# A change to a kernel

A Trainium2 kernel in raw Bass. Each change is traced through the code before it is run; then its result is given, and at the end why.

## The inputs

From the reference program:

~~~python
D_MODEL = 1024
BATCH = 1
SEQ = 512
DEPTH = 1
CHUNK = 64
Q_BLOCK = 128
SB_HEADS = 8
SB_HEAD_DIM = 64
SB_WIDTH = SB_HEADS * SB_HEAD_DIM
GLA_HEADS = 4
GLA_KEY_WIDTH = D_MODEL // 2
GLA_VALUE_WIDTH = D_MODEL
GLA_DK = GLA_KEY_WIDTH // GLA_HEADS
GLA_DV = GLA_VALUE_WIDTH // GLA_HEADS
GLA_GATE_RANK = 16
GLA_GATE_TAU = 16.0
D_FF = 4 * D_MODEL
EPS = 1e-6
SPLIT_SIZES = (SB_WIDTH, SB_WIDTH, SB_WIDTH,
               GLA_KEY_WIDTH, GLA_KEY_WIDTH, GLA_VALUE_WIDTH, GLA_VALUE_WIDTH, GLA_GATE_RANK,
               D_MODEL, D_MODEL)
D_IN = 3 * SB_WIDTH + 2 * GLA_KEY_WIDTH + 2 * GLA_VALUE_WIDTH + GLA_GATE_RANK + 2 * D_MODEL
DEPTH_2 = 2
N_MIXERS = 2
HEAD_DIM = 64
V_DIM = 2 * HEAD_DIM
N_HEADS = D_MODEL // V_DIM
QK_WIDTH = N_HEADS * 2 * HEAD_DIM
V_WIDTH = N_HEADS * V_DIM
ROT_DIM = HEAD_DIM // 4
ROPE_THETA = 500000.0
CONV_WIDTH = 3
CONV_DIM = D_MODEL
D_FF_2 = 4 * D_MODEL
N_ATTN = (DEPTH_2 + 1) // 2
N_CONV = DEPTH_2 // 2
def setup_inputs(seed=0):
    out = dict(first_inputs(seed))
    for name, value in second_inputs(seed + 1).items():
        if name != "x":
            out[name + "_2"] = value
    return out
def setup_inputs(seed=0):
    import zlib
    import numpy as np
    out = dict(_drawn_inputs(seed))
    spreads = {}
    factors = {'norm_mix': 2.86,
     'b_gate_up': 3.639,
     'gla_norm': 21.0,
     'norm_mlp': 25.29,
     'attn_lambda_q2_2': 8.0,
     'attn_lambda_k2_2': 7.622,
     'attn_subln_g_2': 11.337,
     'norm_mlp_pre_2': 2.909,
     'norm_mlp_post_2': 3.159,
     'attn_lambda_q1_2': 64.0,
     'attn_lambda_k1_2': 8.0,
     'norm_mixer_post_2': 2.866}
    for name, (base, spread) in spreads.items():
        noise = np.random.default_rng([zlib.crc32(name.encode()), seed]).standard_normal(out[name].shape)
        drawn = base * np.exp(spread * noise) if base else spread * noise
        out[name] = __import__('jax').numpy.asarray(drawn.astype(out[name].dtype))
    for name, factor in factors.items():
        out[name] = (out[name] * factor).astype(out[name].dtype)
    return out
~~~

## The kernel

This version passes the check below. Parts that the changes do not touch are left out, as marked.

~~~python
from contextlib import ExitStack
import numpy as np
import concourse.bass as bass
from concourse import mybir
F32 = mybir.dt.float32
F32R = mybir.dt.float32r
BF16 = mybir.dt.bfloat16
U8 = mybir.dt.uint8
ALU = mybir.AluOpType
ACT = mybir.ActivationFunctionType
AX = mybir.AxisListType
P = 128
SEQ = 512
D = 1024
TT = SEQ // P
KT = D // P
# ... lines 17 to 21 left out
GLA_HEADS, GLA_DK, GLA_DV, GLA_RANK, GLA_TAU = 4, 128, 256, 16, 16.0
# ... lines 23 to 25 left out
N_GAINS = 2 + 1 + GLA_HEADS + 3 * KT
# ... lines 27 to 32 left out
C_GQ, C_GK, C_GV, C_GOUT, C_LOW = 1536, 2048, 2560, 3584, 4608
# ... lines 34 to 63 left out
def shape_constants():
# ... lines 65 to 75 left out
    for base in (0, DIFF_DIM):
        for part, sign in ((0, -1.0), (half, 1.0)):
            cos[base + part:base + part + half] = np.cos(ang)
            sin[base + part:base + part + half] = sign * np.sin(ang)
# ... lines 80 to 87 left out
def build(nc, w, out):
    ph, n_quads, n_blocks = plan()
    ctx = ExitStack()
    with ctx:
# ... lines 92 to 96 left out
        def sem(name):
            sems[name] = ctx.enter_context(nc.semaphore(name))
            return sems[name]
        x_r = twin("x_r", [P, TT * D], F32R)
        x_tm = sb("x_tm", [P, TT, D])
        a_hi = sb("a_hi", [P, KT, SEQ], F32R)
        a_lo = sb("a_lo", [P, KT, SEQ], F32R)
        h_hi_f = twin("h_hi_f", [P, KT * SEQ], F32)
        h_hi = sb("h_hi", [P, KT, SEQ], F32R)
        h_lo_f = twin("h_lo_f", [P, KT * SEQ], F32)
        h_lo = sb("h_lo", [P, KT, SEQ], F32R)
# ... lines 108 to 110 left out
        y_r = twin("y_r", [P, TT * D], F32R)
# ... lines 112 to 121 left out
        causal_b = sb("causal_b", [P, P], BF16)
        strict_b = sb("strict_b", [P, P], BF16)
        gains = sb("gains", [P, N_GAINS + 1])
        b_gate = gains[:, 3:7]
        convw = gains[:, 7:31].rearrange("p (a b) -> p a b", a=3)
        small = sb("small", [P, 256])
        stat = sb("stat", [P, 7, DIFF_HEADS * TT])
        ps = ctx.enter_context(nc.psum_tensor("ps", [P, 8, 512], F32))
        psf = ps[:].rearrange("p b n -> p (b n)")
        xf = x_tm[:].rearrange("p a b -> p (a b)")
        yf = y_tm[:].rearrange("p a b -> p (a b)")
        hhf = h_hi[:].rearrange("p a b -> p (a b)")
        hlf = h_lo[:].rearrange("p a b -> p (a b)")
        qkf = qk[:].rearrange("p a b -> p (a b)")
        y_fm = yf.rearrange("p (a b) -> p a b", a=KT)
        ident = consts[:, K_ID:K_ID + P]
# ... lines 138 to 146 stand in the diff
        gain_rows = tmp[:, P:2 * P]
        tmp4 = tmp.rearrange("p (a b) -> p a b", a=4)
        junk = qkf[:, 0:1024]
        g_add, g_turn = qkf[:, 7168:8192], qkf[:, 6144:7168]
        y_gained = qkf[:, 1024:1024 + TT * D].rearrange("p (a b) -> p a b", a=TT)
        sb_own = [t % 2 == 1 or t == 0 for t in range(SB_HEADS)]
        sb_sp = [h_hi_f[:, 2048:4096] if own else yf[:, 2048:4096] for own in sb_own]
        sb_lo = [hhf[:, 2048:4096] if own else y_r[:, 2048:4096] for own in sb_own]
        sb_t, sb_w, sb_wlo = ([z_[:, 0:TRI] for z_ in v] for v in (sb_sp, sb_sp, sb_lo))
        sb_hi = hhf[:, 0:2048]
        sb_whi = sb_hi[:, 0:TRI]
        sbv_hi = arena_r[:, 0:2048].rearrange("p (a b) -> p a b", a=TT)
        sbv_lo = arena_r[:, 2048:4096].rearrange("p (a b) -> p a b", a=TT)
        o_sb = tmp4
        o_hi, o_lo = sbv_hi, sbv_lo
        g_q, g_k = h_lo_f[:, 0:2048], h_lo_f[:, 2048:4096]
        g_f = [qkf[:, 4096:6144], qkf[:, 6144:8192], h_hi_f[:, 0:2048], h_hi_f[:, 2048:4096]]
        g_at = yf[:, 2048:4096]
        g_kt = h_hi_f[:, 0:1536]
        g_state = [h_hi_f[:, 2048:3072], h_hi_f[:, 3072:4096], yf[:, 0:1024]]
        g_o = [h_lo_f[:, 2048:3072], h_lo_f[:, 3072:4096], yf[:, 1024:2048], yf[:, 2048:3072]]
        silu = arena[:, 0:4096].rearrange("p (a b) -> p a b", a=TT)
        ahf = a_hi[:].rearrange("p a b -> p (a b)")
        alf = a_lo[:].rearrange("p a b -> p (a b)")
# ... lines 171 to 173 left out
        pair_hi = [z_.rearrange("p (a b) -> p a b", a=4) for z_ in (y_r[:, 0:2048], hhf[:, 0:2048])]
        pair_raw = [z_.rearrange("p (a b) -> p a b", a=4) for z_ in (yf[:, 2048:4096], h_hi_f[:, 2048:4096])]
        pair_lo = [z_.rearrange("p (a b) -> p a b", a=4) for z_ in (y_r[:, 2048:4096], hhf[:, 2048:4096])]
        pair_v = [[hlf[:, 2048 * u + 1024 * z_:2048 * u + 1024 * (z_ + 1)].rearrange("p (i n) -> p i n", i=TT) for z_ in range(2)]
                  for u in range(2)]
        o_tm = [qkf[:, SEQ * t:SEQ * (t + 1)] for t in range(DIFF_HEADS)]
        ot_hi = [arena_r[:, 2560:3072], arena_r[:, 3584:4096]] + [a_hi[:, t] for t in range(2, DIFF_HEADS)]
        ot_lo = [arena_r[:, 3072:3584], qkrf[:, 7680:8192]] + [a_lo[:, t] for t in range(2, DIFF_HEADS)]
# ... lines 182 to 199 left out
        low_in = sem("low_in")
# ... lines 201 to 204 left out
        up_in = sem("up_in")
# ... lines 206 to 234 left out
        low_split, low_mm, low_out, up_mm = sem("low_split"), sem("low_mm"), sem("low_out"), sem("up_mm")
# ... lines 236 to 257 left out
        turn_base, n = {}, 0
        for name, k in turns.items():
            turn_base[name] = n
            n += k
        turn_banks = {"h": 0, "o_gla": ph["proj_sb"].b % 2, "h_mlp0": ph["mlp0"].b % 2,
                      "h_mix1": ph["qkv"].b % 2, "h_mlp1": ph["mlp1"].b % 2,
                      "h_conv": ph["conv_in"].b % 2, "h_mlp2": ph["mlp2"].b % 2}
        G_GLA, G_SUBLN = 0, 2
        GAIN_LOADS = 4
        SB_Z, SIDE = 2048, 7
        DIFF_S = [{3: 1024 + 512 * c, 2: 2048 + 512 * c, 0: 2432 + 512 * c, 1: 3072 + 256 * c} for c in range(2)]
        DIFF_TURN, DIFF_OUT = 1024, 7
        first_pair, first_part = ph["qkv"].q, ph["w_o_first"].q
        bank_done, bank_free, u_out, u_read, silu_done = sem("bank_done"), sem("bank_free"), sem("u_out"), sem("u_read"), sem("silu_done")
        go_out = sem("go_out")
        clamped = sem("clamped")
        last_tap = sem("last_tap")
# ... lines 275 to 280 stand in the diff
            def __call__(self, ins):
                self.n += 1
                ins.then_inc(self.sm, 1)
                self.eng.wait_ge(self.sm, self.n)
        def slot_fill(p, blk, qi):
            if p.quads == 1:
                return (p.q + blk + 2) // 2 + 1
            assert p.q % 2 == 0
            return p.q // 2 + blk + 2
        def tok_block(dst, blk):
            return dst[:, :, bass.ds(blk * NBLK, NBLK)]
        def fm_tiles(dst, blk, c):
            return dst.rearrange("p (a b) -> p a b", a=8)[:, 4 * blk + 2 * c:4 * blk + 2 * c + 2]
        def fm_block(dst, blk):
            return dst.rearrange("p (a b) -> p a b", a=8)[:, 4 * blk:4 * blk + 4]
        def clear_y(eng, n):
            nc.vector.memset(yf, 0.0).then_inc(y_clear, 1)
            eng.wait_ge(y_clear, n)
        woven = [(name, blk) for name in WOVEN for blk in range(ph[name].blocks)]
        woven_quads = [(g, qi) for g, (name, blk) in enumerate(woven) for qi in range(ph[name].quads)]
# ... lines 301 to 332 left out
        def pairs(eng, p, blocks=None, peel=0):
# ... lines 334 to 337 left out
            left = blocks - peel
            if left == 2:
                yield peel
            elif left > 2:
# ... lines 342 to 345 left out
        def _(sp):
# ... lines 347 to 373 left out
            w_in = w["w_in"][0]
            p = ph["sb_qk"]
            for half in range(2):
                for i in (2 * half, 2 * half + 1):
                    sp.dma_start(x_tm[:, i], w["x"][0, P * i:P * (i + 1), :]).then_inc(x_in[i], 16)
                load_quad(p, 0, 0, half, cols(w_in, C_SBQ))
            load(p, 1, 1, cols(w_in, C_SBQ))
            stream("sb_v", cols(w_in, C_SBV))
            stream("g_qk", cols(w_in, C_GQ))
            stream("g_v", cols(w_in, C_GV))
            stream("gate_sb", cols(w_in, C_GATE_SB))
            stream("proj_sb", cols(w["w_proj_sb"][0]))
            stream("g_out", cols(w_in, C_GOUT))
            stream("gate_gla", cols(w_in, C_GATE_GLA))
# ... lines 388 to 393 left out
            for p in range(PAIRS):
                for z_ in range(3):
                    n = first_pair + 3 * p + z_
                    cs = slice(D * z_ + PAIR_COLS * p, D * z_ + PAIR_COLS * (p + 1))
                    load_one(n, w_raw[:, n % 2].rearrange("p a n -> p (a n)").rearrange("p (k n) -> p k n", k=KT),
# ... lines 399 to 417 left out
        def _(pool):
            dma = pool.dma_start
            pstep = Steps(pool, pool_step)
            def gain_row(dst, name, row=None):
                src = w[name] if row is None else w[name][row]
                dma(dst, src.rearrange("(a n) -> a n", a=1).partition_broadcast(P)).then_inc(grow_in, 16)
# ... lines 424 to 430 left out
                for pair in ((0, 1), (2, 3)):
                    for n in (add, turn_):
                        for i in pair:
                            if n is not None:
                                refine(name, n, i)
            pstep(nc.gpsimd.memset(halves, -0.5))
            rows = [(w["gla_norm"][0].rearrange("(k p) -> k p", p=P), 2), (w["attn_subln_g_2"], 1),
                    (w["b_gate_up"][0].rearrange("(k p) -> k p", p=P), GLA_HEADS),
                    (w["conv_w_2"][0].rearrange("c (k p) -> (c k) p", p=P), 3 * KT)]
            r = 0
            for src, n in rows:
                dma(gain_rows[r:r + n], src).then_inc(gains_in, 16)
                r += n
            assert r == N_GAINS
            refine_tiles("h")
            dma(consts[:, K_ID + P:K_STRICT + P], w["shape_consts"][:, K_ID + P:K_STRICT + P]).then_inc(consts_in, 16)
# ... lines 447 to 455 stand in the diff
                nc.gpsimd.tensor_tensor(sp[:, AFTER[0] + P:AFTER[0] + 2 * P], sp[:, COL[1] + P:COL[1] + 2 * P],
                                        sp[:, COL[2]:COL[2] + P], ALU.add)
                for j in range(3):
                    last = nc.gpsimd.tensor_copy(sp[:, AFTER[j]:AFTER[j] + P], sp[:, COL[j + 1]:COL[j + 1] + P])
                last.then_inc(sp_after, 1)
            def level_diff(n):
                h = 1 << n
                pool.wait_ge(sb_pv, 6 if n == 0 else SB_HEADS)
                if n == 1:
                    pool.wait_ge(osb_lo, TT)
                if n >= 4:
                    pool.wait_ge(g_mm, n - 2)
                b2 = b_cum.rearrange("p (m two n) -> p m two n", two=2, n=h)
                f2 = g_f[n % 4].rearrange("p (m two n) -> p m two n", two=2, n=h)
                mid = b2[:, :, 0, h - 1:h].to_broadcast([P, 2048 // (2 * h), h])
                nc.gpsimd.tensor_tensor(f2[:, :, 1], b2[:, :, 1], mid, ALU.subtract)
                nc.gpsimd.tensor_tensor(f2[:, :, 0], mid, b2[:, :, 0], ALU.subtract).then_inc(g_diff, 1)
# ... lines 473 to 487 left out
            dma(x_tm[:], w["x"][0].rearrange("(i p) n -> p i n", p=P)).then_inc(x_again, 16)
# ... lines 489 to 496 left out
            dma(tmp[:, 0:2 * SEQ], w["shape_consts"][:, K_COS:K_MASKS]).then_inc(tables_in, 16)
            for n, name in enumerate(("q1", "k1", "q2", "k2")):
                dma(lam_in[:, n], w[f"attn_lambda_{name}_2"].partition_broadcast(P)).then_inc(tables_in, 16)
            half = ROT // 2
            pool.wait_ge(rot_clear, 2)
            for p in range(PAIRS):
                for z_ in range(2):
                    pool.wait_ge(raw_out, 4 * p + 2 * z_ + 2)
                    if p:
                        pool.wait_ge(rope_done, 2 * p + z_ - 1)
                    r2 = rot[z_].rearrange("p (a b) -> p a b", a=2)
                    for base in (0, DIFF_DIM):
                        for a, b in ((0, half), (half, 0)):
                            dma(r2[base + a:base + a + half],
                                pair_raw[p % 2][base + b:base + b + half, 2 * z_:2 * z_ + 2]).then_inc(swapped[z_], 16)
# ... lines 512 to 528 left out
        def _(pe):
            mm = nc.tensor.matmul
# ... lines 531 to 553 left out
            def ordered_block(p, blk, u, hi, lo, name):
# ... lines 555 to 558 left out
                def tile(j, qi, part=range(QUAD)):
                    s = slot_of(p, u, qi)
                    js = slice(P * j, P * (j + 1))
                    for a in part:
                        k = QUAD * qi + a
                        for x, (left, right) in enumerate(((hi[:, k, js], w_hi[:, s, a]), (hi[:, k, js], w_lo[:, s, a]),
                                                           (lo[:, k, js], w_hi[:, s, a]))):
                            last = mm(ps[:, bank0 + j], left, right, start=(k == 0 and x == 0), stop=(k == KT - 1 and x == 2))
# ... lines 567 to 582 left out
            def multiply(hi, lo, s, qi, bank0, quads, token_major, halves=False):
                for a in range(QUAD):
                    k = QUAD * qi + a
                    for j in range(4):
# ... lines 587 to 591 left out
                        for x, (left, right) in enumerate(parts):
                            last = mm(ps[:, bank0 + j], left, right, start=(k == 0 and x == 0),
                                      stop=(k == QUAD * quads - 1 and x == 2), skip_group_check=halves)
                return last
            def multiply_ordered(hi, lo, s, bank0):
                for j in range(TT):
                    js = slice(P * j, P * (j + 1))
                    for a in range(QUAD):
                        k = QUAD + a
                        for x, (left, right) in enumerate(((hi[:, k, js], w_hi[:, s, a]), (hi[:, k, js], w_lo[:, s, a]),
                                                           (lo[:, k, js], w_hi[:, s, a]))):
                            last = mm(ps[:, bank0 + j], left, right, start=False, stop=(a == QUAD - 1 and x == 2))
# ... lines 604 to 606 left out
            def multiply_half(hi, lo, s, bank0, half, ks=range(QUAD), qi=0):
                ts_ = slice(SEQ // 2 * half, SEQ // 2 * (half + 1))
                for a in ks:
                    k = QUAD * qi + a
                    for j in range(4):
                        js = slice(P * j, P * (j + 1))
                        for x, (left, right) in enumerate(((w_hi, hi), (w_hi, lo), (w_lo, hi))):
                            last = mm(ps[:, bank0 + j, ts_], left[:, s, a, js], right[:, k, ts_],
                                      start=(half == 0 and k == 0 and x == 0), stop=False, skip_group_check=True)
                return last
            def half_pass(s, qi, bank0, half, x, js=range(4)):
                left, right = ((w_hi, a_hi), (w_hi, a_lo), (w_lo, a_hi))[x]
                ts_ = slice(SEQ // 2 * half, SEQ // 2 * (half + 1))
                for j in js:
                    for a in range(QUAD):
                        last = mm(ps[:, bank0 + j, ts_], left[:, s, a, P * j:P * (j + 1)], right[:, QUAD * qi + a, ts_],
# ... lines 623 to 639 left out
            def begin_h():
# ... lines 641 to 659 left out
                multiply(a_hi, a_lo, s1, 1, bank0, 2, False, True).then_inc(quad_done, 1)
# ... lines 661 to 690 left out
            A, H = (a_hi, a_lo), (h_hi, h_lo)
# ... lines 692 to 718 left out
            for _ in range(10):
                mm(ps[:, 0, 0:P], ident, ident, start=True, stop=True, skip_group_check=True)
# ... lines 721 to 723 left out
            for qi in range(2):
# ... lines 725 to 727 left out
                multiply(hi=a_hi, lo=a_lo, s=slot_of(p, 0, qi), qi=qi, bank0=4 * (p.b % 2), quads=2,
                         token_major=True).then_inc(quad_done, 1)
                if qi == 0:
                    pe.wait_ge(banks_free, p.b)
                    pe.wait_ge(gains_in, GAIN_LOADS * 16)
                    nc.tensor.transpose(ps[:, SIDE, 0:N_GAINS], gain_rows[0:N_GAINS],
                                        ident[0:N_GAINS, 0:N_GAINS]).then_inc(gains_turned, 1)
            def woven_piece(m, j):
# ... lines 736 to 748 left out
                for a in range(QUAD):
# ... lines 750 to 756 left out
                    for x, (left, right) in enumerate(parts):
                        last = mm(ps[:, j], left, right, start=(k == 0 and x == 0), stop=(k == QUAD * quads - 1 and x == 2))
# ... lines 759 to 770 left out
            def sb_scores(t):
# ... lines 772 to 775 left out
                for j in (0, 1, 3, 2):
                    out_ = z[:, COL[j]:COL[j] + SEQ - P * j]
                    js = slice(P * j, P * (j + 1))
                    for x, (k_, q_) in enumerate(((kh, qh), (kh, ql), (kl, qh))):
                        mm(out_, k_[:, js], q_[:, P * j:], start=(x == 0 and j != 3), stop=True, skip_group_check=True)
                for j in range(TT):
                    last = mm(z[:, COL[j]:COL[j] + P], ident_b[:], strict_b[:], start=False, stop=True, skip_group_check=True)
                last.then_inc(z_ready, 1)
            def sb_sums(t):
                pe.wait_ge(sp_lo, t + 1)
                for part in (sb_hi, sb_lo[t]):
                    for c, n in ((0, 512), (512, 512), (1024, 256)):
                        mm(z[:, c:c + n], ntri[:], part[:, c:c + n], start=False, stop=True, skip_group_check=True)
                    for j in range(3):
                        n, c = SEQ - P * (j + 1), COL[j] + P
                        last = mm(z[:, c:c + n], nones[:], part[:, AFTER[j]:AFTER[j] + n], start=False, stop=True,
                                  skip_group_check=True)
                last.then_inc(c_ready, 1)
            def sb_values(t):
                pe.wait_ge(sbw_lo, t + 1)
                if t:
                    pe.wait_ge(osb_out, t)
                else:
                    pe.wait_ge(u_out, GLA_HEADS)
                vs = slice(P * (t // 2), P * (t // 2 + 1))
                for j in range(TT):
                    ws = slice(COL[j], COL[j] + SEQ - P * j)
                    for x, (v_, w_) in enumerate(((sbv_hi, sb_whi), (sbv_hi, sb_wlo[t]), (sbv_lo, sb_whi))):
                        last = mm(ps[:, SIDE, P * j:], v_[:, j, vs], w_[:, ws], start=(j == 0 and x == 0), stop=True,
                                  skip_group_check=True)
# ... lines 806 to 823 stand in the diff
            for h in range(GLA_HEADS):
                feed(1)
                gate_up(h)
            for t in range(SB_HEADS):
                if t:
                    feed(4)
                sb_sums(t)
                feed(1)
                if t < SB_HEADS - 1:
                    sb_scores(t + 1)
                feed(1)
                sb_values(t)
            def level(n):
                if n:
                    pe.wait_ge(g_fac, n)
                    pe.wait_ge(g_sel, n)
                else:
                    pe.wait_ge(w_exp, SB_HEADS)
                    pe.wait_ge(osb_out, SB_HEADS)
                left, right = (g_k, g_q) if n == 0 else (g_f[(n - 1) % 4], g_f[(n - 1) % 4])
                for m in range(16):
                    ms = slice(P * m, P * (m + 1))
                    last = mm(psf[:, 2048 + P * m:2048 + P * (m + 1)], left[:, ms], right[:, ms], start=True, stop=True)
                last.then_inc(g_mm, 1)
            def state_parts(c, col):
                for h in range(GLA_HEADS):
                    m = 3 * h + c
                    last = mm(psf[:, col + GLA_DV * h:col + GLA_DV * (h + 1)], g_kt[:, P * m:P * (m + 1)],
                              x_tm[:, c, GLA_DV * h:GLA_DV * (h + 1)], start=True, stop=True)
                return last
            def gla_out(c):
# ... lines 855 to 857 left out
                for h in range(GLA_HEADS):
                    dst = ps[:, 6 - 2 * (c % 2) + h // 2, GLA_DV * (h % 2):GLA_DV * (h % 2 + 1)]
                    col = SEQ * h + P * c
                    last = mm(dst, g_at[:, col:col + P], x_tm[:, c, GLA_DV * h:GLA_DV * (h + 1)], start=True, stop=(c == 0))
                    if c:
                        last = mm(dst, g_q[:, col:col + P], g_state[c - 1][:, GLA_DV * h:GLA_DV * (h + 1)], start=False, stop=True)
# ... lines 864 to 920 left out
            multiply(a_hi, a_lo, slot_of(p, 0, 1), 1, bank0, 2, False, True).then_inc(quad_done, 1)
# ... lines 922 to 925 left out
            pair_w = [[z_[:, u].rearrange("p a n -> p (a n)").rearrange("p (k n) -> p k n", k=KT) for z_ in (w_hi, w_lo)]
                      for u in range(2)]
            def pair_pass(z_, half, x, fs=range(2)):
                ts_ = slice(SEQ // 2 * half, SEQ // 2 * (half + 1))
                wh, wl = pair_w[(first_pair + z_) % 2]
                left, right = ((wh, a_hi), (wh, a_lo), (wl, a_hi))[x]
                for f in fs:
                    for k in range(KT):
                        last = mm(ps[:, 2 * z_ + f, ts_], left[:, k, P * f:P * (f + 1)], right[:, k, ts_],
# ... lines 935 to 956 left out
            for z_ in range(2):
                for f in range(2):
                    for x in range(1 - z_, 3):
                        last = pair_pass(z_, 1, x, (f,))
                    last.then_inc(quad_done if f else pair_bank, 1)
            def pair_piece(m, c):
                p, z_ = m // 3, m % 3
# ... lines 964 to 968 left out
                if c % 2 == 0:
                    if z_:
                        pe.wait_ge(raw_out, 4 * p + 2 * (z_ - 1) + bank + 1)
                    else:
                        pe.wait_ge(v_lo, 2 * (p - 1) + bank + 1)
                if z_ < 2:
                    fs = slice(P * bank, P * (bank + 1))
                    for k in range(4 * (c % 2), 4 * (c % 2) + 4):
                        for x, (left, right) in enumerate(((wh, a_hi), (wh, a_lo), (wl, a_hi))):
                            last = mm(ps[:, bank], left[:, k, fs], right[:, k], start=(k == 0 and x == 0), stop=(k == KT - 1 and x == 2))
                else:
                    js = slice(P * c, P * (c + 1))
                    out_ = ps[:, bank, PAIR_COLS * (c % 2):PAIR_COLS * (c % 2 + 1)]
                    for k in range(KT):
                        for x, (left, right) in enumerate(((a_hi, wh), (a_hi, wl), (a_lo, wh))):
                            last = mm(out_, left[:, k, js], right[:, k], start=(c % 2 == 0 and k == 0 and x == 0), stop=True,
# ... lines 985 to 992 left out
            def part(blk, j, ks):
                s = (first_part + blk) % 2
                js = slice(P * j, P * (j + 1))
                for k in ks:
                    for x, (left, right) in enumerate(((ot_hi[k], w_hi), (ot_hi[k], w_lo), (ot_lo[k], w_hi))):
                        last = mm(ps[:, j % 2], left[:, js], right[:, s, k], start=(k == 0 and x == 0), stop=(k == QUAD - 1 and x == 2))
                return last
            def part_piece(blk, j):
# ... lines 1001 to 1008 left out
                part(blk, j, range(QUAD)).then_inc(quad_done if j == TT - 1 else part_bank, 1)
            def diff_scores(t):
# ... lines 1011 to 1018 left out
                for steps in (((3, 3), (2, 1)), ((1, 2), (0, 0))):
                    for i0, i1 in steps:
                        for x, (zq, zk) in enumerate(((pair_hi, pair_hi), (pair_hi, pair_lo), (pair_lo, pair_hi))):
                            for c, i in enumerate((i0, i1)):
# ... lines 1023 to 1025 left out
                                mm(psf[:, DIFF_S[c][i]:DIFF_S[c][i] + n], zq[u][rows, f, P * i:P * (i + 1)], zk[u][rows, 2 + f, 0:n],
                                   start=starts, stop=True, skip_group_check=True)
                    for both in steps:
                        for c, i in enumerate(both):
                            col = DIFF_S[c][i] + P * i
                            last = mm(psf[:, col:col + P], ident_b[:], causal_b[:], start=False, stop=True, skip_group_check=True)
# ... lines 1032 to 1041 left out
            def diff_values(t):
# ... lines 1043 to 1048 left out
                for j in range(TT):
                    ws = slice(COL[j], COL[j] + SEQ - P * j)
                    for x, (left, right) in enumerate(((vh, pt_f), (vl, pt_f), (vh, pt_l))):
                        last = mm(ps[:, DIFF_OUT, P * j:], left[:, j, vs], right[:, ws], start=(j == 0 and x == 0), stop=True,
# ... lines 1053 to 1081 left out
            for j in range(2):
                part(0, j, range(0, 2))
            diff_scores(6)
            diff_back(5)
            for j in range(2):
                part(0, j, range(2, QUAD)).then_inc(part_bank, 1)
# ... lines 1088 to 1101 left out
            def rest(blk, j, ks):
                s = slot_of(p, blk, 0)
                js = slice(P * j, P * (j + 1))
                for k in ks:
                    for x, (left, right) in enumerate(((ot_hi[k], w_hi), (ot_hi[k], w_lo), (ot_lo[k], w_hi))):
                        last = mm(ps[:, 4 * blk + j], left[:, js], right[:, s, k - QUAD], start=(k == QUAD and x == 0),
                                  stop=(k == KT - 1 and x == 2))
# ... lines 1109 to 1138 left out
            for _ in range(8):
                mm(ps[:, 0, 0:P], ident, ident, start=True, stop=True, skip_group_check=True)
# ... lines 1141 to 1151 left out
        def _(act):
            step = Steps(act, act_step)
            def split(p, blk, u, qi):
# ... lines 1155 to 1159 left out
                nc.scalar.activation(w_hi[:, s], w_raw[:, s], ACT.Copy).then_inc(hi_ready, 1)
            def first_split(s):
                act.wait_ge(raw_full[s], 16)
                nc.scalar.activation(w_hi[:, s], w_raw[:, s], ACT.Copy).then_inc(hi_ready, 1)
# ... lines 1164 to 1184 left out
            def round_chunk(n, src, dst):
                act.wait_ge(chunk_f32, n)
                nc.scalar.activation(dst, src, ACT.Copy).then_inc(chunk_hi, 1)
# ... lines 1188 to 1214 left out
            def high(name, i):
                for half in range(2):
                    act.wait_ge(turned, turn_base[name] + 2 * i + half + 1)
                    nc.scalar.activation(a_hi[:, 4 * half:4 * half + 4, P * i:P * (i + 1)],
                                         ps[:, tile_bank(name, i, half)].rearrange("p (a b) -> p a b", a=4),
                                         ACT.Copy).then_inc(turned_hi, 1)
# ... lines 1221 to 1276 left out
                return lambda: split(p, p.blocks - 1, 1, qi)
            def turned_out(name, gain, dst):
                for k in range(turns[name]):
                    act.wait_ge(turned, turn_base[name] + k + 1)
                    src = ps[:, turn_bank(name, k)]
                    g = gain(k)
                    if g is None:
                        last = nc.scalar.activation(dst[:, k], src, ACT.Copy)
                    else:
                        last = nc.scalar.activation(dst[:, k], src, ACT.Copy, scale=g)
                    last.then_inc(turned_hi, 1)
            act.dma_start(consts[:, K_ID:K_ID + P], w["shape_consts"][:, K_ID:K_ID + P]).then_inc(ident_in, 16)
            act.dma_start(g_turn, w["norm_mix"][0].rearrange("(a n) -> a n", a=1).partition_broadcast(P)).then_inc(mix_row_in, 16)
            nc.scalar.preload_act_table_set("natural_log_exp_and_others")
            begin_h()
            def sbq_round(blk, bank0):
                nc.scalar.activation(qk_r[:, blk:16:4], ps[:, bank0:bank0 + 4], ACT.Copy,
# ... lines 1294 to 1300 stand in the diff
            def split_quad(n):
                s = n % 2
                act.wait_ge(raw_full[s], 16 * (n // 2 + 1))
                act.wait_ge(quad_done, n - 1)
                nc.scalar.activation(w_hi[:, s], w_raw[:, s], ACT.Copy).then_inc(hi_ready, 1)
            def sb_soft(t):
                act.wait_ge(z_ready, t + 1)
                if t and sb_own[t] == sb_own[t - 1]:
                    act.wait_ge(sb_pv, t)
                elif t:
                    act.wait_ge(sb_pv, t - 1)
                d = sb_t[t]
                nc.scalar.activation(d, z, ACT.Abs).then_inc(sb_abs, 1)
                act.wait_ge(sb_abs, t + 1)
                nc.scalar.activation(d, d, ACT.Exp, scale=-1.0).then_inc(sb_exp, 1)
                act.wait_ge(sb_exp, t + 1)
                nc.scalar.activation(d, d, ACT.Ln, bias=1.0).then_inc(soft_log, 1)
# ... lines 1318 to 1321 left out
            def sb_round(t):
                act.wait_ge(sp_summed, t + 1)
                act.wait_ge(sp_after, t + 1)
                if t:
                    act.wait_ge(sb_pv, t)
                nc.scalar.activation(sb_hi, sb_sp[t], ACT.Copy).then_inc(sp_hi, 1)
            def gate_chain(d, made):
                step(nc.scalar.activation(d, d, ACT.Exp, scale=-1.0))
                step(nc.scalar.activation(d, d, ACT.Ln, bias=1.0))
                nc.scalar.activation(d, d, ACT.Exp, scale=-1.0).then_inc(made, 1)
            def gate_tiles(tiles, g):
                group_moved(act, g)
                gate_chain(fm_block(tiles, woven[g][1]), gates_made)
            def silu_gate(blk):
                act.wait_ge(clamped, blk + 1)
                gate_chain(tmp, gates_made)
            def level_exp(n):
# ... lines 1339 to 1344 stand in the diff
                act.wait_ge(up_mm, h + 1)
                nc.scalar.activation(u_gate[:, SEQ * h:SEQ * (h + 1)], ps[:, SIDE], ACT.Identity,
                                     bias=b_gate[:, h:h + 1]).then_inc(u_out, 1)
            for t in range(SB_HEADS):
                n = 6 + 3 * (t // 2)
                sb_weights(t)
                if t == SB_HEADS - 1:
                    break
                if t % 2 == 0:
                    split_quad(n + 2)
                sb_soft(t + 1)
                if t % 2:
                    split_quad(n + 4)
                sb_round(t + 1)
                if t % 2 == 0:
                    split_quad(n + 3)
# ... lines 1361 to 1370 left out
            for k in range(TT):
                nc.scalar.activation(o_hi[:, k], o_sb[:, k], ACT.Copy).then_inc(osb_hi, 1)
# ... lines 1373 to 1404 left out
            def gla_high(i):
                for half in range(2):
                    act.wait_ge(turned, turn_base["o_gla"] + 2 * i + half + 1)
                    src = ps[:, 6 - 2 * (i % 2) + half].rearrange("p (a b) -> p a b", a=4)
                    for n in range(2):
                        last = nc.scalar.activation(a_hi[:, 4 * half + n:4 * half + 4:2, P * i:P * (i + 1)], src[:, n:4:2],
                                                    ACT.Copy, scale=gains[:, G_GLA + n:G_GLA + n + 1])
# ... lines 1412 to 1431 left out
            def pair_raw_out(p, z_, f):
                act.wait_ge(quad_done if f else pair_bank, first_pair + 3 * p + z_ + 1 if f else 3 * p + z_ + 1)
                if p >= 2 and f == 0 and z_ == 0:
                    act.wait_ge(s_mm, 4 * p - 4)
                nc.scalar.activation(pair_raw[p % 2][:, 2 * z_ + f], ps[:, 2 + f if (p, z_) == (0, 1) else f], ACT.Copy,
                                     scale=1.0 if z_ else DIFF_DIM ** -0.5).then_inc(raw_out, 1)
            def pair_round(p, z_):
                act.wait_ge(rope_done, 2 * p + z_ + 1)
                nc.scalar.activation(pair_hi[p % 2][:, 2 * z_:2 * z_ + 2], pair_raw[p % 2][:, 2 * z_:2 * z_ + 2],
                                     ACT.Copy).then_inc(qk_hi, 1)
            def pair_v_hi(p, b):
# ... lines 1443 to 1445 left out
                nc.scalar.activation(pair_v[p % 2][0][:, 2 * b:2 * b + 2], ps[:, b].rearrange("p (i n) -> p i n", i=2),
                                     ACT.Copy).then_inc(v_hi, 1)
# ... lines 1448 to 1455 left out
            def diff_round(t):
                act.wait_ge(p_turned, t + 1)
                nc.scalar.activation(pt_f, psf[:, DIFF_TURN:DIFF_TURN + TRI], ACT.Copy).then_inc(pt_hi, 1)
# ... lines 1459 to 1461 left out
            def o_copy(t):
                act.wait_ge(o_mm, t + 1)
                nc.scalar.activation(o_tm[t], ps[:, DIFF_OUT], ACT.Copy).then_inc(o_copied, 1)
# ... lines 1465 to 1469 left out
            def o_high(t, bank):
                act.wait_ge(o_turned, t + 1)
                nc.scalar.activation(ot_hi[t], ps[:, bank], ACT.Copy, scale=gains[:, N_GAINS:N_GAINS + 1]).then_inc(ot_high, 1)
            def part_move(blk, j):
# ... lines 1474 to 1477 left out
                nc.scalar.activation(y_tm[:, j, NBLK * blk:NBLK * (blk + 1)], ps[:, j % 2],
                                     ACT.Copy).then_inc(part_out if j < TT - 1 else banks_free, 1)
# ... lines 1480 to 1555 left out
            def conv_hi(blk, bank0):
                if blk in (2, 3):
                    act.wait_ge(banks_free, p.b + blk + 1)
                    for a in range(4):
                        k = 4 * (blk - 2) + a
                        nc.scalar.activation(qk[:, 8 + k], y_fm[:, k], ACT.Copy, scale=convw[:, 2, k:k + 1]).then_inc(last_tap, 1)
# ... lines 1562 to 1573 left out
        def _(dve):
            step = Steps(dve, dve_step)
            tt, ts, stt = nc.vector.tensor_tensor, nc.vector.tensor_scalar, nc.vector.scalar_tensor_tensor
            def split(p, blk, u, qi):
# ... lines 1578 to 1581 left out
                tt(w_lo[:, s], w_raw[:, s], w_hi[:, s].bitcast(F32), ALU.subtract).then_inc(lo_ready, 1)
            def first_split(s):
                dve.wait_ge(hi_ready, s + 1)
                tt(w_lo[:, s], w_raw[:, s], w_hi[:, s].bitcast(F32), ALU.subtract).then_inc(lo_ready, 1)
# ... lines 1586 to 1615 left out
            def lo_chunk(n, src, hi, dst):
                dve.wait_ge(chunk_hi, n)
                tt(dst, src, hi.bitcast(F32), ALU.subtract).then_inc(chunk_lo, 1)
            def mlp(name, chunks, exps, acc, first_tile):
                p = ph[name]
                def rounds(r, tail=False):
                    for u in range(4):
# ... lines 1623 to 1649 left out
                        for c in range(2):
# ... lines 1651 to 1653 left out
                            tt(h_lo[:, ks], tmp4[:, 2 * c:2 * c + 2], h_hi[:, ks].bitcast(F32), ALU.subtract).then_inc(chunk_lo, 1)
# ... lines 1655 to 1671 left out
            def low(name, i):
                for half in range(2):
                    dve.wait_ge(turned_hi, turn_base[name] + 2 * i + half + 1)
                    cs = (slice(None), slice(4 * half, 4 * half + 4), slice(P * i, P * (i + 1)))
                    tt(a_lo[cs], ps[:, tile_bank(name, i, half)].rearrange("p (a b) -> p a b", a=4),
                       a_hi[cs].bitcast(F32), ALU.subtract).then_inc(turned_lo, 1)
# ... lines 1678 to 1765 left out
            def turned_out(name, gain, hi, lo):
                for k in range(turns[name]):
# ... lines 1768 to 1770 left out
                    if g is None:
                        last = tt(lo[:, k], src, hi[:, k].bitcast(F32), ALU.subtract)
                    else:
                        last = stt(lo[:, k], src, g, hi[:, k].bitcast(F32), ALU.mult, ALU.subtract)
                    last.then_inc(turned_lo, 1)
            dve.wait_ge(mix_row_in, 16)
            begin_h()
            def sbq_lo_part(blk, bank0):
                dve.wait_ge(qkv_hi, blk + 1)
                stt(qk_r[:, 2 + blk:16:4], ps[:, bank0:bank0 + 4], 1.0 if blk else SB_DIM ** -0.5,
                    qk_r[:, blk:16:4].bitcast(F32), ALU.mult, ALU.subtract).then_inc(banks_free, 1)
            def sbv_lo_part(blk, bank0):
                dve.wait_ge(qkv_hi, 3)
                tt(sbv_lo, ps[:, bank0:bank0 + 4], sbv_hi.bitcast(F32), ALU.subtract).then_inc(banks_free, 1)
            phase("sb_qk", sbq_lo_part)
            dve.wait_ge(consts_in, 48)
            dve.wait_ge(ident_in, 16)
            nc.vector.tensor_copy(ntri[:], consts[:, K_NTRI:K_NTRI + P]).then_inc(consts_r, 1)
            nc.vector.tensor_copy(nones[:], consts[:, K_NONE:K_NONE + P]).then_inc(consts_r, 1)
            nc.vector.tensor_copy(ident_b[:], ident).then_inc(consts_r, 1)
            nc.vector.tensor_copy(causal_b[:], tmp[:, 0:P]).then_inc(consts_r, 1)
# ... lines 1792 to 1798 stand in the diff
            nc.vector.tensor_copy(gains[:, 0:N_GAINS], ps[:, SIDE, 0:N_GAINS]).then_inc(gains_out, 1)
            dve.wait_ge(gains_out, 1)
            step(ts(gains[:, N_GAINS:N_GAINS + 1], gains[:, G_SUBLN:G_SUBLN + 1], 1.0 - LAMBDA_INIT, None, ALU.mult))
            split(p, 0, 0, 1)
            dve.wait_ge(quad_done, quad_at(p, 0, 2))
            sbv_lo_part(0, 4 * (p.b % 2))
            z = psf[:, SB_Z:SB_Z + TRI]
            def split_quad(n):
                s = n % 2
                dve.wait_ge(hi_ready, n + 1)
                tt(w_lo[:, s], w_raw[:, s], w_hi[:, s].bitcast(F32), ALU.subtract).then_inc(lo_ready, 1)
            def sb_softplus(t):
                dve.wait_ge(soft_log, t + 1)
                stt(sb_sp[t][:, 0:TRI], z, 0.0, sb_t[t], ALU.max, ALU.add).then_inc(sp_made, 1)
                dve.wait_ge(sp_made, t + 1)
                tile = lambda c: sb_sp[t][:, c:c + P]
                tt(tile(AFTER[1] + P), tile(COL[2] + P), tile(COL[3]), ALU.add).then_inc(sp_pair, 1)
                dve.wait_ge(sp_pair, t + 1)
                tt(tile(AFTER[0] + 2 * P), tile(COL[1] + 2 * P), tile(AFTER[1] + P), ALU.add).then_inc(sp_summed, 1)
            def sb_softplus_lo(t):
                dve.wait_ge(sp_hi, t + 1)
                tt(sb_lo[t], sb_sp[t], sb_hi.bitcast(F32), ALU.subtract).then_inc(sp_lo, 1)
            def sb_weights_lo(t):
                dve.wait_ge(w_exp, t + 1)
                tt(sb_wlo[t], sb_w[t], sb_whi.bitcast(F32), ALU.subtract).then_inc(sbw_lo, 1)
            def sb_out(t):
                dve.wait_ge(sb_pv, t + 1)
                rows = slice(SB_DIM * (t % 2), SB_DIM * (t % 2) + SB_DIM)
                nc.vector.tensor_copy(o_sb[rows, t // 2], ps[rows, SIDE]).then_inc(osb_out, 1)
            def move(g, j):
# ... lines 1829 to 1831 left out
                if name == "g_qk":
                    dst = (g_k if blk else g_q)[:, SEQ * j:SEQ * (j + 1)]
                    ins = nc.vector.tensor_copy(dst, src) if blk else ts(dst, src, GLA_DK ** -0.5, None, ALU.mult)
# ... lines 1835 to 1837 left out
                    ins = nc.vector.tensor_copy(silu[:, j, NBLK * blk:NBLK * (blk + 1)], src)
                elif name == "proj_sb":
                    dve.wait_ge(gates_made, blk + 1)
                    d = fm_block(gates_sb, blk)[:, j]
                    ins = tt(d, src, d, ALU.mult)
                else:
                    tiles = gates_sb if name == "gate_sb" else gates_gla
                    ins = ts(fm_block(tiles, blk)[:, j], src, GATE_MIN, None, ALU.max)
                ins.then_inc(banks_free if (g, j) == (len(woven) - 1, 3) else bank_free, 1)
            def gate_sum():
                dve.wait_ge(gate_log, 1)
                step(stt(u_gate, u_gate, 0.0, u_abs, ALU.min, ALU.subtract))
            def gate_keep():
                step(nc.vector.memset(keep, 1.0))
                step(nc.vector.memset(keep.rearrange("p (m n) -> p m n", n=P)[:, :, 0:1], 0.0))
            def gate_scan():
# ... lines 1854 to 1861 stand in the diff
                sb_weights_lo(t)
                split_quad(n + 2)
                if t == 0:
                    move(g, 0)
                    move(g, 1)
                sb_softplus(t + 1)
                sb_out(t)
                if t:
                    move(g, 0)
                    move(g, 1)
                sb_softplus_lo(t + 1)
                move(g, 2)
                move(g, 3)
                split_quad(n + 3)
                sb_weights_lo(t + 1)
                sb_softplus(t + 2)
# ... lines 1878 to 1937 left out
            for k in range(TT):
                dve.wait_ge(osb_hi, k + 1)
                tt(o_lo[:, k], o_sb[:, k], o_hi[:, k].bitcast(F32), ALU.subtract).then_inc(osb_lo, 1)
# ... lines 1941 to 1969 left out
            tt(g_f[(LEVELS + 1) % 4].rearrange("p (m n) -> p m n", n=P), b_chunk[:, :, P - 1:P].to_broadcast([P, 16, P]), b_chunk,
               ALU.subtract).then_inc(g_diff, 1)
# ... lines 1972 to 2007 left out
            def gla_high(i):
                for half in range(2):
                    dve.wait_ge(turned, turn_base["o_gla"] + 2 * i + half + 1)
                    src = ps[:, 6 - 2 * (i % 2) + half].rearrange("p (a b) -> p a b", a=4)
                    for n in range(2):
                        last = ts(a_hi[:, 4 * half + n:4 * half + 4:2, P * i:P * (i + 1)], src[:, n:4:2],
                                  gains[:, G_GLA + n:G_GLA + n + 1], None, ALU.mult)
                    last.then_inc(turned_hi, 1)
            def gla_low(i):
                for half in range(2):
                    dve.wait_ge(turned_hi, turn_base["o_gla"] + max(4, 2 * i + half + 1))
                    src = ps[:, 6 - 2 * (i % 2) + half].rearrange("p (a b) -> p a b", a=4)
                    for n in range(2):
                        cs = (slice(None), slice(4 * half + n, 4 * half + 4, 2), slice(P * i, P * (i + 1)))
                        last = stt(a_lo[cs], src[:, n:4:2], gains[:, G_GLA + n:G_GLA + n + 1], a_hi[cs].bitcast(F32),
                                   ALU.mult, ALU.subtract)
# ... lines 2024 to 2078 left out
            def rope(p, z_):
                sw = rot[z_].rearrange("p (a b) -> p a b", a=2)
                tiles = pair_raw[p % 2][:, 2 * z_:2 * z_ + 2]
                dve.wait_ge(swapped[z_], 64 * (p + 1))
# ... lines 2083 to 2085 left out
            def pair_low(p, z_):
                dve.wait_ge(qk_hi, 2 * p + z_ + 1)
                ks = slice(2 * z_, 2 * z_ + 2)
                tt(pair_lo[p % 2][:, ks], pair_raw[p % 2][:, ks], pair_hi[p % 2][:, ks].bitcast(F32), ALU.subtract).then_inc(qk_lo, 1)
            def pair_v_lo(p, b):
                dve.wait_ge(v_hi, 2 * p + b + 1)
                vh, vl = pair_v[p % 2]
                tt(vl[:, 2 * b:2 * b + 2], ps[:, b].rearrange("p (i n) -> p i n", i=2), vh[:, 2 * b:2 * b + 2].bitcast(F32),
                   ALU.subtract).then_inc(v_lo, 1)
# ... lines 2095 to 2113 left out
            def diff_low(t):
                dve.wait_ge(pt_hi, t + 1)
                tt(pt_l, psf[:, DIFF_TURN:DIFF_TURN + TRI], pt_f.bitcast(F32), ALU.subtract).then_inc(pt_lo, 1)
# ... lines 2117 to 2138 left out
            def o_low(t, bank):
                dve.wait_ge(ot_high, t + 1)
                stt(ot_lo[t], ps[:, bank], gains[:, N_GAINS:N_GAINS + 1], ot_hi[t].bitcast(F32), ALU.mult, ALU.subtract).then_inc(ot_low, 1)
# ... lines 2142 to 2150 left out
            step(tt(lam[:, 4:5], lam[:, 3:4], lam[:, 2:3], ALU.subtract))
            step(ts(lam[:, 5:6], lam[:, 4:5], LAMBDA_INIT, None, ALU.subtract))
# ... lines 2153 to 2253 left out
_INS = ["x", "norm_mix", "w_in", "w_gate_up", "b_gate_up", "gla_norm", "w_proj_sb", "w_proj_gla", "w_out", "norm_mlp",
# ... lines 2255 to 2269 left out
~~~

## The check

Each version is built for the chip and then run in the instruction-level simulator with its race detector on. The run must end, and the outputs must be finite and agree with the reference within bounds. A version can fail by a data race, a semaphore race, a deadlock, NaN or inf, wrong values, a read of memory that it has not written, or a refusal by the build. The simulator fills memory that was never written with NaN and refuses most reads of bytes that still belong to an earlier tile.

## Change 1, to the kernel above

~~~diff
--- before.py
+++ after.py
@@ -138,9 +138,11 @@
         strict = consts[:, K_STRICT:K_STRICT + P]
         b_cum = yf[:, 0:2048]
         tmp = arena[:, 4096:6144]
-        low_raw, low_hi, low_lo = yf[:, 0:1024], y_r[:, 1024:2048], y_r[:, 2048:3072]
-        w_up16 = yf[0:GLA_RANK, 3072:3584]
-        low_t = yf[0:GLA_RANK, 3584:4096]
+        low_raw = yf[:, 0:1024].rearrange("p (a b) -> p a b", a=KT)
+        low_f = y_r[:, 1024:2048].bitcast(F32)
+        low_w = y_r[:, 1024:2048].rearrange("p (a b) -> p a b", a=KT)
+        up_f, up_w = yf[:, 3072:3584], y_r[:, 2048:2560]
+        low_t = y_r[:, 3584:4096]
         u_gate, u_abs, keep = yf[:, 0:2048], xf[:, 0:2048], xf[:, 0:2048]
         lam_in = arena[:, 2560:2560 + 4 * DIFF_DIM].rearrange("p (a b) -> p a b", a=4)
         masks_f = arena[:, 0:(LEVELS + 1) * P]
@@ -275,6 +277,7 @@
         gates_made = sem("gates_made")
         gains_turned, gains_out = sem("gains_turned"), sem("gains_out")
         low_split_hi, sem_grstd = sem("low_split_hi"), sem("gla_rstd_ready")
+        low_clear, up_hi, up_lo, low_rest = sem("low_clear"), sem("up_hi"), sem("up_lo"), sem("low_rest")
         class Steps:
             def __init__(self, eng, sm):
                 self.eng, self.sm, self.n = eng, sm, 0
@@ -447,9 +450,12 @@
             dma(tmp[:, 0:P], w["shape_consts"][:, K_CAUSAL:K_CAUSAL + P]).then_inc(consts_in, 16)
             dma(masks_f, w["shape_consts"][:, K_MASKS:K_ALL]).then_inc(consts_in, 16)
             pool.wait_ge(turned, turn_base["h"] + 8)
-            dma(low_raw.rearrange("p (a b) -> p a b", a=KT),
-                w["w_in"][0][:, C_LOW:C_LOW + P].rearrange("(a p) n -> p a n", p=P)).then_inc(low_in, 16)
-            dma(w_up16, w["w_gate_up"][0]).then_inc(up_in, 16)
+            dma(low_raw, w["w_in"][0][:, C_LOW:C_LOW + P].rearrange("(a p) n -> p a n", p=P)).then_inc(low_in, 16)
+            nc.gpsimd.memset(low_f, 0.0).then_inc(low_clear, 1)
+            nc.gpsimd.memset(up_f, 0.0).then_inc(low_clear, 1)
+            pool.wait_ge(low_clear, 2)
+            for part in range(4):
+                dma(up_f[32 * part:32 * part + GLA_RANK], w["w_gate_up"][0]).then_inc(up_in, 16)
             def sb_after(t):
                 pool.wait_ge(sp_made, t + 1)
                 sp = sb_sp[t]
@@ -806,18 +812,18 @@
                 last.then_inc(sb_pv, 1)
             def gate_low():
                 pe.wait_ge(low_split, 1)
-                hi8, lo8 = (z_.rearrange("p (a b) -> p a b", a=KT) for z_ in (low_hi, low_lo))
                 for k in range(KT):
-                    for x, (left, right) in enumerate(((hi8, a_hi), (hi8, a_lo), (lo8, a_hi))):
-                        last = mm(ps[:, SIDE], left[:, k], right[:, k], start=(k == 0 and x == 0), stop=(k == KT - 1 and x == 2))
+                    for x, right in enumerate((a_hi, a_lo)):
+                        last = mm(ps[:, SIDE], low_w[:, k], right[:, k], start=(k == 0 and x == 0), stop=(k == KT - 1 and x == 1))
                 last.then_inc(low_mm, 1)
             def gate_up(h):
                 if h:
                     pe.wait_ge(u_out, h)
                 else:
-                    pe.wait_ge(low_out, 1)
-                    pe.wait_ge(up_in, 16)
-                mm(ps[:, SIDE], w_up16[:, GLA_DK * h:GLA_DK * (h + 1)], low_t, start=True, stop=True).then_inc(up_mm, 1)
+                    pe.wait_ge(low_out, 2)
+                    pe.wait_ge(low_rest, 1)
+                    pe.wait_ge(up_lo, 1)
+                mm(ps[:, SIDE], up_w[:, GLA_DK * h:GLA_DK * (h + 1)], low_t, start=True, stop=True).then_inc(up_mm, 1)
             sb_scores(0)
             pe.wait_ge(gains_out, 1)
             gate_low()
@@ -1294,7 +1300,10 @@
                                      scale=1.0 if blk else SB_DIM ** -0.5).then_inc(qkv_hi, 1)
             phase("sb_qk", sbq_round)
             act.wait_ge(low_in, 16)
-            nc.scalar.activation(low_hi, low_raw, ACT.Copy).then_inc(low_split_hi, 1)
+            act.wait_ge(low_clear, 1)
+            nc.scalar.activation(low_w[:, :, 0:GLA_RANK], low_raw[:, :, 0:GLA_RANK], ACT.Copy).then_inc(low_split_hi, 1)
+            act.wait_ge(up_in, 64)
+            nc.scalar.activation(up_w, up_f, ACT.Copy).then_inc(up_hi, 1)
             act.wait_ge(low_split, 1)
             phase("sb_v", lambda blk, bank0: nc.scalar.activation(sbv_hi, ps[:, bank0:bank0 + 4], ACT.Copy).then_inc(qkv_hi, 1))
             z = psf[:, SB_Z:SB_Z + TRI]
@@ -1339,6 +1348,10 @@
                 act.wait_ge(g_diff, n + 1)
                 nc.scalar.activation(g_f[n % 4], g_f[n % 4], ACT.Exp, scale=1.0 / GLA_TAU).then_inc(g_exp, 1)
             sb_soft(0)
+            act.wait_ge(low_mm, 1)
+            nc.scalar.activation(low_t[0:64], ps[0:64, SIDE], ACT.Copy).then_inc(low_out, 1)
+            act.wait_ge(low_out, 1)
+            nc.scalar.activation(low_t[96:P], low_t[0:32].bitcast(F32), ACT.Copy).then_inc(low_out, 1)
             sb_round(0)
             act.wait_ge(gains_out, 1)
             for h in range(GLA_HEADS):
@@ -1792,7 +1805,10 @@
             ts(strict_b[:], strict, 1.0, 1e30, ALU.subtract, ALU.mult).then_inc(consts_r, 1)
             step(nc.vector.tensor_copy(masks[:].rearrange("p a b -> p (a b)"), masks_f))
             dve.wait_ge(low_split_hi, 1)
-            tt(low_lo, low_raw, low_hi.bitcast(F32), ALU.subtract).then_inc(low_split, 1)
+            tt(low_w[:, :, 32:32 + GLA_RANK], low_raw[:, :, 0:GLA_RANK], low_w[:, :, 0:GLA_RANK].bitcast(F32),
+               ALU.subtract).then_inc(low_split, 1)
+            dve.wait_ge(up_hi, 1)
+            tt(up_w[96:P], up_f[96:P], up_w[96:P].bitcast(F32), ALU.subtract).then_inc(up_lo, 1)
             p = ph["sb_v"]
             split(p, 0, 0, 0)
             dve.wait_ge(gains_turned, 1)
@@ -1854,8 +1870,8 @@
                 nc.vector.tensor_tensor_scan(b_cum, keep, u_gate, 0.0, ALU.mult, ALU.add).then_inc(b_ready, 1)
                 dve.wait_ge(b_ready, 1)
             sb_softplus(0)
-            dve.wait_ge(low_mm, 1)
-            nc.vector.tensor_copy(low_t, ps[0:GLA_RANK, SIDE]).then_inc(low_out, 1)
+            dve.wait_ge(low_out, 1)
+            tt(low_t[64:96], ps[0:32, SIDE], low_t[0:32].bitcast(F32), ALU.subtract).then_inc(low_rest, 1)
             sb_softplus_lo(0)
             for t in range(0, SB_HEADS, 4):
                 n, g = 6 + 3 * (t // 2), 3 * t // 4
~~~

### Trace

1. Hunks in order.
 - Views: `low_raw` becomes 3-D on yf 0:1024. `low_f`/`low_w` sit on y_r 1024:2048, `up_w` on y_r 2048:2560, `up_f` on yf 3072:3584, `low_t` on y_r 3584:4096, now F32R over 128 partitions.
 - Four new semaphores: `low_clear`, `up_hi`, `up_lo`, `low_rest`.
 - Pool: two memsets, a wait, and four DMAs of the gate matrix on `up_in`.
 - PE: `gate_low` has two products per k instead of three; `gate_up` contracts over 128 rows with new waits.
 - ACT: rounds 16 columns of `low_w`, then all of `up_w`; after `sb_soft(0)` it makes two pieces of `low_t`.
 - DVE: makes `low_w` columns 32:48, `up_w[96:P]`, and later `low_t[64:96]`.

2. Does the new arithmetic equal the old? `low_w[:, k]` has 128 columns: 0:16 hold W_hi, 32:48 hold W_lo, and the rest hold zero from `nc.gpsimd.memset(low_f, 0.0)`. Against `a_hi` and then `a_lo`, output rows 0:16 are W_hi·(a_hi+a_lo), call this L; rows 32:48 are W_lo·(a_hi+a_lo), call this M; all other rows are zero. The group starts at (k=0, x=0) and stops at (k=7, x=1), 16 matmuls. The old version had three of these four products, so nothing is lost.

3. `low_t` then holds L_hi in 0:16 and M rounded in 32:48 (from `low_t[0:64]`), L−L_hi in 64:80, and L_hi again in 96:112. `up_w` holds U_hi in the blocks at 0, 32 and 64, and U−U_hi at 96. The sum over 128 rows is U_hi·L_hi + U_hi·M + U_hi·(L−L_hi) + U_lo·L_hi. U_lo times the residual and U_lo·M drop out, both second order. Rows 16:32, 48:64, 80:96 and 112:128 are zero on both sides: `up_f` was cleared before the 16-row loads. Values hold, and every one of the 128 rows of both operands is written.

4. Is `low_w` complete before PE reads it? Pool clears it (`low_clear` 1), ACT does `act.wait_ge(low_in, 16)` and `act.wait_ge(low_clear, 1)`, and writes 0:16 (`low_split_hi` 1). DVE waits for that and writes 32:48 (`low_split` 1), and PE waits `low_split` 1. Could value 1 of `low_clear` come from the second memset? The Trainium skill's GPSIMD page says each Q7 core takes the next instruction only after its own share of the last, and completion needs all eight cores. The second memset therefore cannot complete before the first, and 1 means `low_f`.

5. `up_f`: `pool.wait_ge(low_clear, 2)` stands before the four loads, so no load races its clear. The destinations 0:16, 32:48, 64:80 and 96:112 are disjoint. Four loads add 64, and ACT waits for 64, the full total, so partial increments from several DMAs cannot satisfy it early. ACT writes `up_w`; DVE waits `up_hi` 1 and rewrites 96:128 in place, reading `up_f[96:P]` and `up_w[96:P]`. Both SBUF inputs start at partition 96, the same quadrant.

6. Does Pool's earlier memset of 1024:2048 hit live data? It follows `pool.wait_ge(turned, turn_base["h"] + 8)`, the same gate that already let DMAs overwrite 0:1024 and 3072:3584. TT = 4 with two halves each makes 8, all of the turns of h. The printed lines of the first phase place its row buffer in qkf (`g_turn`). The omitted lines of `begin_h` are not visible; no printed line reads yf 1024:2048 between that gate and ACT's old write of `low_hi`.

7. SIDE bank after `gate_low`. ACT waits `low_mm` 1, reads `ps[0:64, SIDE]`, and increments `low_out` to 1. DVE waits `low_out` 1 and then reads `ps[0:32, SIDE]`, so the two reads do not overlap in the bank. ACT waits for its own `low_out` 1 before `low_t[96:P]` reads `low_t[0:32]`; that second copy touches no PSUM. PE's `gate_up(0)` waits `low_out` 2, `low_rest` 1 and `up_lo` 1, so both readers of the bank and all the `low_t` writers are done before it overwrites SIDE. Earlier, `pe.wait_ge(gains_out, 1)` frees SIDE from the gains copy.

8. The removed PE wait on `up_in` is replaced transitively: `up_lo` follows `up_hi`, which follows `up_in` 64. The removed DVE wait on `low_mm` is covered by `low_out` 1, which ACT raises only after it.

9. Can the new waits lock? ACT posts `low_split_hi`, waits `up_in` 64 (Pool depends only on its own memsets there), posts `up_hi`, and then waits `low_split`. DVE posts `low_split` before waiting `up_hi`. There is no cycle. Later, ACT runs `sb_soft(0)` (needs `z_ready` 1), then waits `low_mm`; PE issues `sb_scores(0)` and `gate_low` without needing anything new from ACT. DVE does `sb_softplus(0)` on `soft_log` 1, then waits `low_out` 1, which ACT raises before `sb_round(0)` needs `sp_summed`. PE's `gate_up(0)` needs DVE's `low_rest`, which comes before `sb_softplus_lo(0)`. The order is consistent.

10. Reuse of bytes. `sb_own` is true for t = 0 and t = 1, so those live in h_hi. At t = 2 `sb_soft(2)` writes yf 2048:3328, over `up_w` and part of `up_f`, and the later tail reaches `low_t`. `sb_soft(2)` waits `z_ready` 3, which PE raises after all four `gate_up`s; PE matmuls complete in order. DVE's `up_f` read is ordered through `up_lo`. ACT's `u_gate` writes reach 0:2048, over `low_raw` and `low_w`; the first waits `up_mm` 1, after `gate_low` and `low_split`.

11. Legality. `low_t[64:96]` takes PSUM rows 0:32 and SBUF rows 0:32, one PSUM tensor input, and writes 32 rows at quadrant 64. ACT copies 32 rows from 0 to 96. All starts are multiples of 32. The skill's VectorE model treats input and output quadrants separately, consistent with differing starts. `low_w[:, :, 32:48]` and `low_raw[:, :, 0:16]` are both [128, 8, 16]. Matmul operands are both F32R, with N = 512 filling one bank.

12. One legality question remains: `low_f` is an F32 view of an F32R tensor, written by memset and then read as F32R. Zero is exact in any rounding, and the skill states no rule against it. That leaves a builder objection unproven. The four extra semaphores add little; the total cannot be formed.

13. Weighing: the riskiest new access is `gate_up(0)` reading `low_t`, built by two engines in three pieces; `low_out` 2 and `low_rest` 1 close it. Residual doubts are the F32-typed memset and the unseen use of yf 1024:2048. The forecast is a pass.

Verdict before the run: it passes the check (chance of passing: 80 in 100).

### Result

The version passed the check. It also gave the right result on a Trainium2 chip.

## Why change 1 passed

A near version failed with a data race:

~~~text
PsumBankConflict: PSUM bank conflict (core 0): DVE READ(ps) and the earlier Activation READ(ps) both use PSUM bank 7, partitions 0-31, and nothing orders them: the earlier instruction is Activation instruction #32 and engine DVE is only synchronized with Activation instructions through #31.
Prior Instruction I-10154 : ACT Activation out=[dt.float32r@y_r_52_set+396800:[[4096, 32], [1, 512]]] in=[dt.float32@ps_set+3584:[[4096, 32], [1, 512]], 0, 1, 0] func=ActivationFunctionType.Copy  update:S[low_out]++1
[cut]
~~~

From that version to this one:

~~~diff
--- before.py
+++ after.py
@@ -1351,5 +1351,6 @@
             act.wait_ge(low_mm, 1)
             nc.scalar.activation(low_t[0:64], ps[0:64, SIDE], ACT.Copy).then_inc(low_out, 1)
-            nc.scalar.activation(low_t[96:P], ps[0:32, SIDE], ACT.Copy).then_inc(low_out, 1)
+            act.wait_ge(low_out, 1)
+            nc.scalar.activation(low_t[96:P], low_t[0:32].bitcast(F32), ACT.Copy).then_inc(low_out, 1)
             sb_round(0)
             act.wait_ge(gains_out, 1)
~~~

The easiest place to break is PSUM bank 7 (`SIDE`) after `gate_low`, which two engines read to build `low_t`. ACT reads `ps[0:64, SIDE]` and raises `low_out` to 1. DVE's `dve.wait_ge(low_out, 1)` then admits `tt(low_t[64:96], ps[0:32, SIDE], ...)`.

In the near version ACT's second copy also read `ps[0:32, SIDE]`, and DVE waited for only one increment. The message blames that copy: 32 partitions of bank 7 into offset 396800 = 96·4096 + 3584, which is `low_t[96:P]`. DVE was synchronized only through #31, likely the first copy. The printed part does not give the DVE instruction; likely it is the `low_rest` subtraction.

Here the second copy reads `low_t[0:32].bitcast(F32)` from SBUF, so ACT's last read of the bank before DVE's is the one that `low_out` 1 certifies. The added `act.wait_ge(low_out, 1)` makes the first copy complete before its result is read back. PE's `low_out` 2, `low_rest` 1 and `up_lo` 1 hold `gate_up(0)` until all pieces exist.

The rule comes from the message and the Trainium skill's PSUM page, which agree: two engines may not be in one bank and quadrant together, two reads included. The near version on a chip: not run.

The trace in hindsight. The forecast was right. Step 7 decided it: it noted that the `low_t[96:P]` copy "touches no PSUM" and that DVE waits for `low_out` 1. The near version has the same DVE wait; what separates the two is the source of that copy, with ACT's own wait before it. Step 6 rested in part on the left-out lines of `begin_h`. Step 12 left open a builder objection to the F32 memset under `low_w`; the pass settles that the build accepts it. The chip run gave the right result, which bears out the value argument of steps 2 and 3 for these inputs.

To carry over. When a change lets two engines evacuate one PSUM bank and quadrant, list every read of it on each engine and check that each read is ordered after the other engine's earlier ones, here by a wait that covers the last of them, since two reads conflict as well. A later copy can be taken from the SBUF result, behind a wait on the write that made it.
